# A change to a kernel

A Trainium2 kernel in raw Bass for eight cores. Each change is traced through the code before it is run; then its result is given, and at the end why.

## The inputs

From the reference program:

~~~python
D_MODEL = 2048
BATCH = 1
SEQ = 256
DEPTH = 1
CHUNK = 64
MEM_LEN = 256
Q_BLOCK = 128
TOKEN_BLOCK = 128
EPS = 1e-6
ROPE_THETA = 10000.0
A_WIDTH = D_MODEL // 2
A_HEADS = 8
A_HEAD_DIM = A_WIDTH // A_HEADS
IDX_HEADS = 16
IDX_DIM = 64
TOP_K_MAX = 256
POOL_WIDTH = D_MODEL // 4
POOL_WINDOWS = (2, 4, 8, 16)
POOL_GROUP = POOL_WIDTH // 4
M_WIDTH = D_MODEL // 4
M_HEADS = 4
M_HEAD_DIM = M_WIDTH // M_HEADS
IN_SPLITS = (A_WIDTH, A_WIDTH, A_WIDTH, IDX_HEADS * IDX_DIM, IDX_DIM, IDX_HEADS, POOL_WIDTH, M_WIDTH)
IN_WIDTH = 3 * A_WIDTH + IDX_HEADS * IDX_DIM + IDX_DIM + IDX_HEADS + POOL_WIDTH + M_WIDTH
MIX_WIDTH = A_WIDTH + POOL_WIDTH + M_WIDTH
PEER_HEADS = 8
N_KEYS = 128
N_EXPERTS = N_KEYS * N_KEYS
PEER_TOPK = 16
PEER_KEY_DIM = 256
kernel_name = 'hybrid_dsa_pool_mem_peer_block'
_drawn_inputs = setup_inputs
def setup_inputs(seed: int = 0) -> dict:
    key = jax.random.key(seed)
    ks = jax.random.split(key, 20)
    f32 = jnp.float32
    def nrm(k, shape, scale):
        return jax.random.normal(k, shape, f32) * scale
    def gain(k, shape):
        return 1.0 + 0.02 * jax.random.normal(k, shape, f32)
    L = DEPTH
    return {
        'x': jax.random.normal(ks[0], (BATCH, SEQ, D_MODEL), f32),
        'mem': jax.random.normal(ks[1], (BATCH, MEM_LEN, D_MODEL), f32),
        'attn_norm_gain': gain(ks[2], (L, D_MODEL)),
        'w_in': nrm(ks[3], (L, D_MODEL, IN_WIDTH), D_MODEL ** -0.5),
        'q_norm_gain': gain(ks[4], (L, A_HEAD_DIM)),
        'k_norm_gain': gain(ks[5], (L, A_HEAD_DIM)),
        'pool_w': nrm(ks[6], (L, len(POOL_WINDOWS), POOL_GROUP, POOL_GROUP), POOL_GROUP ** -0.5),
        'pool_scale': gain(ks[7], (L, POOL_WIDTH)),
        'mem_norm_gain': gain(ks[8], (L, D_MODEL)),
        'w_mem_kv': nrm(ks[9], (L, D_MODEL, 2 * M_WIDTH), D_MODEL ** -0.5),
        'mq_norm_gain': gain(ks[10], (L, M_HEAD_DIM)),
        'mk_norm_gain': gain(ks[11], (L, M_HEAD_DIM)),
        'w_out': nrm(ks[12], (L, MIX_WIDTH, D_MODEL), MIX_WIDTH ** -0.5),
        'ffn_norm_gain': gain(ks[13], (L, D_MODEL)),
        'peer_w_q': nrm(ks[14], (L, D_MODEL, PEER_HEADS * PEER_KEY_DIM), D_MODEL ** -0.5),
        'peer_sub_keys_1': nrm(ks[15], (L, N_KEYS, PEER_KEY_DIM // 2), (PEER_KEY_DIM // 2) ** -0.5),
        'peer_sub_keys_2': nrm(ks[16], (L, N_KEYS, PEER_KEY_DIM // 2), (PEER_KEY_DIM // 2) ** -0.5),
        'peer_u': nrm(ks[17], (L, N_EXPERTS, D_MODEL), D_MODEL ** -0.5),
        'peer_v': nrm(ks[18], (L, N_EXPERTS, D_MODEL), 0.5),
    }
def setup_inputs(seed=0):
    import zlib
    import numpy as np
    out = dict(_drawn_inputs(seed))
    spreads = {}
    factors = {'q_norm_gain': 14.053,
     'k_norm_gain': 11.666,
     'mem_norm_gain': 6.411,
     'mq_norm_gain': 6.713,
     'mk_norm_gain': 7.367,
     'pool_scale': 8.0,
     'ffn_norm_gain': 5.012}
    for name, (base, spread) in spreads.items():
        noise = np.random.default_rng([zlib.crc32(name.encode()), seed]).standard_normal(out[name].shape)
        drawn = base * np.exp(spread * noise) if base else spread * noise
        out[name] = jnp.asarray(drawn.astype(out[name].dtype))
    for name, factor in factors.items():
        out[name] = (out[name] * factor).astype(out[name].dtype)
    return out
~~~

## The kernel

This version passes the check below. Parts that the changes do not touch are left out, as marked.

~~~python
from contextlib import ExitStack
import concourse.bass as bass
from concourse import mybir
import numpy as np
F32 = mybir.dt.float32
F32R = mybir.dt.float32r
U32 = mybir.dt.uint32
ALU = mybir.AluOpType
ACT = mybir.ActivationFunctionType
AX_X = mybir.AxisListType.X
CORES = 8
P = 128
D = 2048
S = 256
T = S // CORES
J = P // T
SB = S // P
KT = D // P
C = D // J
EPS = 1e-6
A_HEADS, M_HEADS, IDX_HEADS, DH = 8, 4, 16, 128
POOL_WINDOWS = (2, 4, 8, 16)
PEER_HEADS, N_KEYS, TOPK = 8, 128, 16
N_EXPERTS = N_KEYS * N_KEYS
GROUPS = PEER_HEADS // J
PICKS = GROUPS * TOPK
SHARED = (8, 4)
NOWHERE = 65536.0
SEL_W = T + J * T
HALO = max(POOL_WINDOWS)
OWN = HALO + T
KI_W = 64 + IDX_HEADS
ATT_TOPK = 64
ATT_SCALE = 128.0 ** -0.5
IDX_SCALE = 64.0 ** -0.5
NOT_ADMISSIBLE = -1e38
TAKEN = -3e38
MASKED = -1e30
EARLY = [("ident", P), ("gain_a", KT), ("pad_early", 48)]
SEL = [("sel", SEL_W)]
LATE = [("gain_m", KT), ("adm", S // 64), ("rope_k", SB * 2 * 64), ("rope_q", 2 * 64),
        ("iota", TOPK), ("pool_w", J * P), ("keys", 2 * N_KEYS), ("pad_late", 28)]
SPREAD = [("head_gain", 4 * DH), ("pool_scale", P), ("resid", C)]
WIDTH = dict(EARLY + SEL + LATE + SPREAD)
FIRST, N_EARLY, N_CONST = {}, 0, 0
# ... lines 46 to 48 left out
N_EARLY = FIRST["sel"]
N_LATE, N_SPREAD = FIRST["sel"] + SEL_W, FIRST["head_gain"]
UNITS = []
# ... lines 52 to 57 left out
N_WEIGHTS = len(UNITS)
UNITS += [(f"{_x}{_g}", _i) for _x in "uv" for _g in range(GROUPS) for _i in range(TOPK)]
AT = {u: n for n, u in enumerate(UNITS)}
IS_U = [u[0] in ("u0", "u1") for u in UNITS]
PE_COUNT = [sum(not x for x in IS_U[:n + 1]) for n in range(len(UNITS))]
U_COUNT = [sum(IS_U[:n + 1]) for n in range(len(UNITS))]
UNIT = 2048
SLOTS = 10
EXTRA_BEFORE = {AT["km", 1]: ["ownT", "kz", "kT"], AT["km", 2]: ["x_rows0", "x_rows1"],
                AT["vm", 0]: ["mem_rows0", "mem_rows1"]}
EXTRA = [x for n in sorted(EXTRA_BEFORE) for x in EXTRA_BEFORE[n]]
SLOT_OF, FREED, LOADS = [], [], []
NOT_GATHERED = [SLOTS + EXTRA.index(x) for x in ("mem_rows0", "mem_rows1")]
# ... lines 71 to 86 left out
def build(nc, a, out):
    with ExitStack() as ctx:
        def sb(name, shape, dt=F32):
            return ctx.enter_context(nc.sbuf_tensor(name, shape, dt))[tuple(slice(None) for _ in shape)]
        def sem(name):
            return ctx.enter_context(nc.semaphore(name))
# ... lines 93 to 95 left out
        with ExitStack() as split:
            def sb_split(name, shape):
                return split.enter_context(nc.sbuf_tensor(name, shape, F32R))[tuple(slice(None) for _ in shape)]
# ... lines 99 to 109 left out
        cst = sb("cst", [P, N_CONST])
        w_ki = sb("w_ki", [P, KT, KI_W])
        ownT = sb("ownT", [P, KT, SEL_W])
        spare_b = region_b[:, KT * P:]
        spare_k = kT[:, A_HEADS // 2:, :].rearrange("p h s -> p (h s)")
        def const(name):
            return cst[:, FIRST[name]:FIRST[name] + WIDTH[name]]
# ... lines 117 to 157 left out
        qiT = spare_k[:, 768:1024].rearrange("p (c t) -> p c t", c=2)
        relu = w_ki[:, :, :].rearrange("p k n -> p (k n)")[:, 0:4 * S].rearrange("p (h c s) -> p h c s", h=2, c=2)
        w_ki_spare = w_ki[:, :, :].rearrange("p k n -> p (k n)")[:, 4 * S:4 * S + P]
        score = sb("score", [P, S])
        mbias = kiT
# ... lines 163 to 166 left out
        pool_scale_rows, spread = qr[:, :, :].rearrange("p g d -> p (g d)")[0:J, 0:P], qr[:, :, :].rearrange("p g d -> p (g d)")[0:J, P:2 * P]
        late_rows = w_ki[:, :, :].rearrange("p k n -> p (k n)")[0:J, :]
        gain_f_rows, late_spread = late_rows[:, 0:C], late_rows[:, C:C + P]
        gain_qk = head_gain[:, 2, :]
# ... lines 171 to 186 left out
            def take(n):
                at[0] += n
                return r[:, at[0] - n:at[0]]
            return {
                "qz": take(256), "qT": take(256).rearrange("p (w t) -> p w t", w=2),
                "score": take(256).rearrange("p (w n) -> p w n", w=2),
                "best": take(32).rearrange("p (w k) -> p w k", w=2),
                "where": take(32).bitcast(U32).rearrange("p (w k) -> p w k", w=2),
                "where_f": take(32).rearrange("p (w k) -> p w k", w=2),
                "cand": take(256), "pick": take(16), "at": take(16).bitcast(U32),
                "ab": take(32).bitcast(U32).rearrange("p (w k) -> p w k", w=2),
                "ab_f": take(32).rearrange("p (w k) -> p w k", w=2),
                "sel": take(512).rearrange("p (w k m) -> p w k m", w=2, k=TOPK),
                "i12": take(32).rearrange("p (w k) -> p w k", w=2),
                "e": take(16).bitcast(U32), "g": take(16), "sum": take(1), "inv": take(1),
                "h": take(16), "act": take(16), "w": take(16),
            }
        routed = [routing(g) for g in range(GROUPS)]
        spread_w = [spare_b[:, 512 * (g + 1):512 * (g + 2)].rearrange("p (k t) -> p k t", k=TOPK) for g in range(GROUPS)]
        listed = mem_rows[:, :, :].rearrange("p b d -> p (b d)")
        numbers, place_of = kiz[:, :, :].rearrange("p b f -> p (b f)"), fold[:, 0:PICKS]
        small = kcs[:, :, :, :, :].rearrange("p b n g f -> p (b n g f)")
        expert, found, later = small[:, 0:32], small[:, 32:64].bitcast(U32), small[:, 64:96]
        rank, skipped, kept = small[:, 96:128], small[:, 128:160], small[:, 160:192]
        v_expert, best_rank = small[:, 192:224].bitcast(U32), small[:, 224:240]
        owner, owner_u = small[:, 240:252], small[:, 256:268].bitcast(U32)
        owner_tile_u, owner_row_u = small[:, 272:284].bitcast(U32), small[:, 288:300].bitcast(U32)
        owner_tile, owner_row, shared_w = small[:, 304:316], small[:, 320:332], small[:, 336:348]
        def cols(g):
            return slice(TOPK * (GROUPS - 1 - g), TOPK * (GROUPS - g))
        def shares(g):
            return slice(SHARED[0] * g, SHARED[0] * g + SHARED[g])
        qcs_flat, kidup_flat = qcs[:, :, :, :].rearrange("p n g f -> p (n g f)"), kidup[:, :, :].rearrange("p b f -> p (b f)")
        at_share = [qcs_flat[:, 128 * g:128 * g + SHARED[g] * TOPK].rearrange("p (s k) -> p s k", s=SHARED[g]) for g in range(GROUPS)]
        at_value = [kidup_flat[:, 128 * g:128 * g + SHARED[g] * TOPK].rearrange("p (s k) -> p s k", s=SHARED[g]) for g in range(GROUPS)]
        to_tile = [score[:, :].rearrange("p (s k) -> p s k", s=SHARED[0]),
                   kiT[:, 0:SHARED[1] * TOPK].rearrange("p (s k) -> p s k", s=SHARED[1])]
        to_row = [tmp[:, 0, :].rearrange("p (s r) -> p s r", s=SHARED[0]), tmp[:, 1, 0:SHARED[1] * P].rearrange("p (s r) -> p s r", s=SHARED[1])]
        to_token = [region_b[:, 1024 * i:1024 * (i + 1)] for i in range(2)]
        result = own1
        acc = ctx.enter_context(nc.psum_tensor("acc", [P, 4 * 512], F32))
        bank = [acc[:, i * 512:(i + 1) * 512] for i in range(4)]
        bank += [ctx.enter_context(nc.psum_tensor(f"bank{i}", [P, 512], F32))[:, :] for i in range(4, 8)]
        const_in, late_in = sem("const_in"), sem("late_in")
        x_in = [sem(f"x_in{b}") for b in range(SB)]
        mem_in = [sem(f"mem_in{b}") for b in range(SB)]
        w_ki_in, rows_in = sem("w_ki_in"), sem("rows_in")
        gains_psum, resid_psum, resid_evac = sem("gains_psum"), sem("resid_psum"), sem("resid_evac")
        slot_in = [sem(f"slot_in{i}") for i in range(SLOTS + len(EXTRA))]
        gathered = [None if i in NOT_GATHERED else sem(f"gathered{i}") for i in range(SLOTS + len(EXTRA))]
        pe_used, u_used = sem("pe_used"), sem("u_used")
        ssq_done, var_done, std_done, rstd_done = sem("ssq_done"), sem("var_done"), sem("std_done"), sem("rstd_done")
        masks_done, sel_done = sem("masks_done"), sem("sel_done")
        w_hi_done, w_lo_done, keys_used = sem("w_hi_done"), sem("w_lo_done"), sem("keys_used")
        wki_hi_done, wki_lo_done, xt_hi_done = sem("wki_hi_done"), sem("wki_lo_done"), sem("xt_hi_done")
        xt_psum, xt_evac, own_psum, own_evac = sem("xt_psum"), sem("xt_evac"), sem("own_psum"), sem("own_evac")
        mt_psum, mt_evac = sem("mt_psum"), sem("mt_evac")
        own_in, wi_psum, wi_evac = sem("own_in"), sem("wi_psum"), sem("wi_evac")
        o_ssq_done, o_var_done, o_std = sem("o_ssq_done"), sem("o_var_done"), sem("o_std")
        ki_psum, ki_evac, ki_roped, ki_t, kiT_evac = (sem(x) for x in ("ki_psum", "ki_evac", "ki_roped", "ki_t", "kiT_evac"))
        wi_spread = sem("wi_spread")
        own1_evac, qi_roped, qi_t, qiT_evac = sem("own1_evac"), sem("qi_roped"), sem("qi_t"), sem("qiT_evac")
        idx_psum, idx_relu, score_psum = sem("idx_psum"), sem("idx_relu"), sem("score_psum")
        q_var, q_std, q_roped, q_t, qT_evac = (sem(x) for x in ("q_var", "q_std", "q_roped", "q_t", "qT_evac"))
        k_evac, k_ssq_done, k_var, k_std, k_roped = (sem(x) for x in ("k_evac", "k_ssq_done", "k_var", "k_std", "k_roped"))
        k_t, kT_evac = sem("k_t"), sem("kT_evac")
        logit_psum, logit_shift, prob_exp, sums_ready = (sem(x) for x in ("logit_psum", "logit_shift", "prob_exp", "sums_ready"))
        prob_t, probT_evac, ctx_psum, ctx_evac = sem("prob_t"), sem("probT_evac"), sem("ctx_psum"), sem("ctx_evac")
        qm_ssq_done = sem("qm_ssq_done")
        own2_evac, qm_var, qm_std, qm_ready = sem("own2_evac"), sem("qm_var"), sem("qm_std"), sem("qm_ready")
        own2_t, own2T_evac, pool_psum = sem("own2_t"), sem("own2T_evac"), sem("pool_psum")
        km_ssq_done, km_var, km_std, km_ready = (sem(x) for x in ("km_ssq_done", "km_var", "km_std", "km_ready"))
        km_t, kmT_evac = sem("km_t"), sem("kmT_evac")
        mprob_exp = sem("mprob_exp")
        mprob_t, mprobT_evac, ctxm_psum, ctxm_evac = sem("mprob_t"), sem("mprobT_evac"), sem("ctxm_psum"), sem("ctxm_evac")
        mix_ready, mix_pool, mix_t, mixT_evac = sem("mix_ready"), sem("mix_pool"), sem("mix_t"), sem("mixT_evac")
        h_done, h_ssq_done, h_sum, h_var_done, h_std, hn_done = (sem(x) for x in ("h_done", "h_ssq_done", "h_sum", "h_var_done", "h_std", "hn_done"))
        hn_t, hnT_evac, hrep_psum = sem("hn_t"), sem("hnT_evac"), sem("hrep_psum")
        pq_evac, pq_t, pqT_evac, pkey_psum, pkey_evac = (sem(x) for x in ("pq_evac", "pq_t", "pqT_evac", "pkey_psum", "pkey_evac"))
        experts_ready, pick_shift, pick_exp = sem("experts_ready"), sem("pick_shift"), sem("pick_exp")
        gelu_done, act_ready = sem("gelu_done"), sem("act_ready")
        numbers_done, list_psum, list_evac, v_marked = (sem(x) for x in ("numbers_done", "list_psum", "list_evac", "v_marked"))
        to_token_ready, to_token_used, shared_psum = (sem(x) for x in ("to_token_ready", "to_token_used", "shared_psum"))
        result_done, out_done = sem("result_done"), sem("out_done")
        dve_step = sem("dve_step")
        block = ctx.enter_context(nc.Block())
        place = [ring[:, i, :] for i in range(SLOTS)] + [{
            "ownT": ownT.rearrange("p k n -> p (k n)")[:, 0:UNIT], "kT": kT.rearrange("p h s -> p (h s)"),
            "kz": kz.rearrange("p b d -> p (b d)"),
            "x_rows0": x_rows[:, 0, :], "x_rows1": x_rows[:, 1, :],
            "mem_rows0": mem_rows[:, 0, :], "mem_rows1": mem_rows[:, 1, :]}[x] for x in EXTRA]
        last_use = {"ownT": (pe_used, PE_COUNT[AT["o2", 7]]), "kz": (k_t, 4), "kT": (logit_psum, 1), "x_rows0": (ctx_psum, 8),
                    "x_rows1": (ctx_psum, 8), "mem_rows0": (ctxm_psum, 4), "mem_rows1": (ctxm_psum, 4)}
        def slot(n):
            return place[SLOT_OF[n]]
        def slot_free(engine, n):
            m = FREED[n]
            if m in last_use:
                engine.wait_ge(*last_use[m])
            elif m is not None and IS_U[m]:
                engine.wait_ge(u_used, U_COUNT[m])
            elif m is not None:
                engine.wait_ge(pe_used, PE_COUNT[m])
        def unit_there(engine, n):
            filled = slot_in if n < N_WEIGHTS else gathered
            engine.wait_ge(filled[SLOT_OF[n]], 16 * LOADS[n])
        def quad(j):
            return slice(j * T, (j + 1) * T)
        @block.sync
        def _(sp):
            sp.dma_start(cst[:, 0:N_EARLY], a["c_early"]).then_inc(const_in, 16)
            for b in range(SB):
                sp.dma_start(x_rows[:, b, :], a["x"][b * P:(b + 1) * P, :]).then_inc(x_in[b], 16)
            for n in range(N_WEIGHTS):
                slot_free(sp, n)
                sp.dma_start(slot(n), a["w"][n]).then_inc(slot_in[SLOT_OF[n]], 16)
                if n == 0:
                    sp.dma_start(x_own, a["x_own"]).then_inc(own_in, 16)
                    sp.dma_start(sel, a["sel"]).then_inc(own_in, 16)
                if n == 2:
                    sp.dma_start(w_ki[:, :, :], a["w_ki"].rearrange("p (k n) -> p k n", k=KT)).then_inc(w_ki_in, 16)
                    sp.dma_start(cst[:, N_LATE:N_SPREAD], a["c_late"]).then_inc(late_in, 16)
                    sp.dma_start(head_gain_rows, a["head_gain"]).then_inc(rows_in, 16)
                    sp.dma_start(qr[0:J, :, :], a["pool_scale"].rearrange("j (g d) -> j g d", g=2)).then_inc(rows_in, 16)
                if n == AT["wo", 4]:
                    sp.wait_ge(score_psum, 1)
                    sp.wait_ge(qm_ssq_done, 1)
                    sp.dma_start(late_rows[:, 0:C + P], a["gain_f"]).then_inc(rows_in, 16)
                if n in (5, 6):
                    b = n - 5
                    if b == 0:
                        sp.wait_ge(o_ssq_done, 1)
                        sp.wait_ge(ssq_done, SB)
                    else:
                        sp.wait_ge(own_psum, 6)
                    sp.dma_start(mem_rows[:, b, :], a["mem"][b * P:(b + 1) * P, :]).then_inc(mem_in[b], 16)
            sp.wait_ge(result_done, 1)
            sp.dma_start(out, result[:, :]).then_inc(out_done, 16)
            sp.wait_ge(out_done, 16)
        @block.gpsimd
        def _(pool):
            pool.wait_ge(h_done, 1)
            pool.iota(numbers, [[1, P]], base=0, channel_multiplier=0, allow_small_or_imprecise_dtypes=True)
            pool.iota(place_of, [[P, PICKS]], base=0, channel_multiplier=1, allow_small_or_imprecise_dtypes=True).then_inc(numbers_done, 1)
            for g in range(GROUPS):
                pool.wait_ge(experts_ready, g + 1)
                for k in range(TOPK):
                    n = AT[f"u{g}", k]
                    slot_free(pool, n)
                    pool.indirect_dma_start(
                        out=slot(n), out_offset=None, in_=a["u"],
                        in_offset=bass.IndirectOffsetOnAxis(ap=routed[g]["e"][:, k:k + 1], axis=0),
                    ).then_inc(gathered[SLOT_OF[n]], 16)
            pool.wait_ge(v_marked, 1)
            for g in range(GROUPS):
                for k in range(TOPK):
                    n = AT[f"v{g}", k]
                    at = cols(g).start + k
                    slot_free(pool, n)
                    pool.indirect_dma_start(
                        out=slot(n), out_offset=None, in_=a["v"],
                        in_offset=bass.IndirectOffsetOnAxis(ap=v_expert[:, at:at + 1], axis=0),
                        bounds_check=N_EXPERTS - 1, oob_is_err=False,
                    ).then_inc(gathered[SLOT_OF[n]], 16)
        @block.tensor
        def _(pe):
            mm, tr = nc.tensor.matmul, nc.tensor.transpose
            def used(ins):
                ins.then_inc(pe_used, 1)
            def transpose_x():
                for m in range(8):
                    b, k0 = m // 4, 4 * (m % 4)
                    if m % 4 == 0:
                        pe.wait_ge(x_in[b], 16)
                    if m >= 4:
                        pe.wait_ge(xt_evac, m - 3)
                    for i in range(4):
                        ins = tr(bank[4 + m % 4][:, i * P:(i + 1) * P], x_rows[:, b, (k0 + i) * P:(k0 + i + 1) * P], ident)
                    ins.then_inc(xt_psum, 1)
            def transpose_mem(batches):
                for m in batches:
                    b, k0 = m % 2, 4 * (m // 2)
                    if m < 2:
                        pe.wait_ge(mem_in[b], 16)
                    else:
                        pe.wait_ge(mt_evac, m - 1)
                    for i in range(4):
                        ins = tr(bank[6 + m % 2][:, i * P:(i + 1) * P], mem_rows[:, b, (k0 + i) * P:(k0 + i + 1) * P], ident)
                    ins.then_inc(mt_psum, 1)
            def keys_unit(i):
                for kt in (2 * i, 2 * i + 1):
                    pe.wait_ge(w_lo_done, kt + 1)
                    for b in range(SB):
                        rows = slice(b * P, (b + 1) * P)
                        for x, w in ((XT_hi, w_hi), (XT_hi, w_lo), (XT_lo, w_hi)):
                            for half in range(2):
                                ins = mm(bank[2 * b + half], x[:, kt, rows], w[:, kt % 2, half * 512:(half + 1) * 512],
                                         start=kt == 0 and x is XT_hi and w is w_hi, stop=kt == KT - 1 and x is XT_lo)
                    if kt % 2 == 0:
                        ins.then_inc(keys_used, 1)
                used(ins)
            def own1_unit(kt):
                n = AT["o1", kt]
                unit_there(pe, n)
                for j in range(J):
                    ins = mm(bank[4][quad(j), :], ownT[:, kt, 0:T], slot(n)[:, j * 512:(j + 1) * 512],
                             start=kt == 0, stop=kt == KT - 1)
                used(ins)
            def own2_unit(i):
                n = AT["o2", i]
                if i == 0:
                    pe.wait_ge(own1_evac, 1)
                    pe.wait_ge(wi_evac, 1)
                unit_there(pe, n)
                w = slot(n).rearrange("p (k j n) -> p k j n", k=2, j=J)
                for kk in range(2):
                    kt = 2 * i + kk
                    for j in range(J):
                        mm(bank[4][quad(j), 0:P], ownT[:, kt, 0:T], w[:, kk, j, 0:P], start=kt == 0, stop=kt == KT - 1)
                    for j in range(J):
                        ins = mm(bank[5][quad(j), 0:P], ownT[:, kt, T * (j + 1):T * (j + 2)], w[:, kk, j, P:2 * P],
                                 start=kt == 0, stop=kt == KT - 1)
                used(ins)
            def mem_keys_unit(i):
                n = AT["km", i]
                if i == 0:
                    pe.wait_ge(k_evac, 4)
                    pe.wait_ge(mt_evac, 8)
                unit_there(pe, n)
                w = slot(n).rearrange("p (k n) -> p k n", k=4)
                for kk in range(4):
                    kt = 4 * i + kk
                    for b in range(SB):
                        ins = mm(bank[b], memT[:, kt, b * P:(b + 1) * P], w[:, kk, :], start=kt == 0, stop=kt == KT - 1)
                used(ins)
            pe.wait_ge(const_in, 16)
            transpose_x()
            pe.wait_ge(xt_evac, 8)
            pe.wait_ge(own_in, 32)
            for j in range(J):
                ins = mm(bank[4][quad(j), :], sel[:, 0:T], x_own[:, j * C:(j + 1) * C], start=True, stop=True)
            ins.then_inc(resid_psum, 1)
            keys_unit(0)
            pe.wait_ge(sel_done, 1)
            for m in range(6):
                if m >= 2:
                    pe.wait_ge(own_evac, m - 1)
                for i, k in enumerate(range(3 * m, min(3 * m + 3, KT))):
                    ins = mm(bank[6 + m % 2][:, i * SEL_W:(i + 1) * SEL_W], x_own[:, k * P:(k + 1) * P], sel_r, start=True, stop=True)
                ins.then_inc(own_psum, 1)
            pe.wait_ge(wki_lo_done, 1)
            for k in range(KT):
                mm(bank[5][:, 0:S], w_ki_split[:, k, :], XT_hi[:, k, :], start=k == 0, stop=False)
                ins = mm(bank[5][:, 0:S], w_ki_split[:, k, :], XT_lo[:, k, :], start=False, stop=k == KT - 1)
            ins.then_inc(ki_psum, 1)
            pe.wait_ge(own_evac, 6)
            pe.wait_ge(resid_evac, 1)
            own1_unit(0)
            own1_unit(1)
            for i in range(1, 8):
                keys_unit(i)
                own1_unit(2 * i)
                own1_unit(2 * i + 1)
                if i == 1:
                    pe.wait_ge(ki_evac, 1)
                    for b in range(SB):
                        ins = mm(bank[5][:, S + b * 64:S + (b + 1) * 64], score[:, b * P:(b + 1) * P], fold, start=True, stop=True)
                    ins.then_inc(ki_psum, 1)
                    pe.wait_ge(rows_in, 32)
                    mm(bank[6], spread, head_gain_rows, start=True, stop=True)
                    mm(bank[7][:, 0:P], spread, pool_scale_rows, start=True, stop=True).then_inc(gains_psum, 1)
                if i == 2:
                    pe.wait_ge(ki_roped, 1)
                    for b in range(SB):
                        ins = tr(bank[6][:, b * P:(b + 1) * P], kidup[:, b, :], ident)
                    ins.then_inc(ki_t, 1)
                if i >= 4:
                    pe.wait_ge(kiT_evac, 1)
                    transpose_mem(range(2 * i - 8, 2 * i - 6))
            pe.wait_ge(ki_evac, 2)
            for k in range(KT):
                for j in range(J):
                    ins = mm(bank[5][quad(j), 384:388], ownT[:, k, 0:T], w_ki[:, k, 64 + 4 * j:68 + 4 * j],
                             start=k == 0, stop=k == KT - 1)
            ins.then_inc(wi_psum, 1)
            for i in range(3):
                own2_unit(i)
            mem_keys_unit(0)
            pe.wait_ge(qi_roped, 1)
            pe.wait_ge(mt_evac, 8)
            for c in range(2):
                ins = tr(bank[6][:, c * P:(c + 1) * P], qir[:, c * P:(c + 1) * P], ident)
            ins.then_inc(qi_t, 1)
            own2_unit(3)
            pe.wait_ge(qiT_evac, 1)
            pe.wait_ge(kiT_evac, 1)
            for hh in range(2):
                for c in range(2):
                    ins = mm(bank[6 + hh][:, c * S:(c + 1) * S], qiT[64 * hh:64 * hh + 64, c, :], kiT[64 * hh:64 * hh + 64, :],
                             start=True, stop=True)
            ins.then_inc(idx_psum, 1)
            own2_unit(4)
            pe.wait_ge(idx_relu, 2)
            pe.wait_ge(wi_spread, 1)
            for c in range(2):
                for hh in range(2):
                    ins = mm(bank[2][:, 0:S], wi_s[:, 2 * c + hh, :], relu[:, hh, c, :], start=c + hh == 0, stop=c + hh == 2)
            ins.then_inc(score_psum, 1)
            pe.wait_ge(q_roped, 1)
            for g in range(2):
                ins = tr(bank[7][:, g * P:(g + 1) * P], qr[:, g, :], ident)
            ins.then_inc(q_t, 1)
            pe.wait_ge(qT_evac, 1)
            for m in range(4):
                b, h0 = m // 2, 4 * (m % 2)
                pe.wait_ge(k_roped, b + 1)
                if m >= 2:
                    pe.wait_ge(kT_evac, m - 1)
                for h in range(4):
                    ins = tr(bank[6 + m % 2][:, h * P:(h + 1) * P], kz[:, b, (h0 + h) * P:(h0 + h + 1) * P], ident)
                ins.then_inc(k_t, 1)
            pe.wait_ge(kT_evac, 4)
            for g in range(2):
                for j in range(J):
                    ins = mm(bank[6][quad(j), g * S:(g + 1) * S], qT[:, g, quad(j)], kT[:, 4 * g + j, :], start=True, stop=True)
            ins.then_inc(logit_psum, 1)
            for i in range(5, 8):
                own2_unit(i)
            mem_keys_unit(1)
            pe.wait_ge(prob_exp, 2)
            for st in range(SB):
                for g in range(2):
                    ins = tr(bank[6][:, st * S + g * P:st * S + (g + 1) * P], prob[:, g, st * P:(st + 1) * P], ident)
            ins.then_inc(prob_t, 1)
            pe.wait_ge(qm_ready, 1)
            pe.wait_ge(own2_evac, 2)
            tr(bank[7][:, 0:P], qmz, ident)
            tr(bank[7][:, P:2 * P], dz, ident).then_inc(own2_t, 1)
            pe.wait_ge(probT_evac, 2)
            for m in range(8):
                if m == 1:
                    pe.wait_ge(own2T_evac, 2)
                    pe.wait_ge(late_in, 16)
                    for j in range(J):
                        ins = mm(bank[7][quad(j), 2 * P:3 * P], dT[:, quad(j)], pool_w[:, j, :], start=True, stop=True)
                    ins.then_inc(pool_psum, 1)
                    pe.wait_ge(mix_pool, 1)
                if m >= 2:
                    pe.wait_ge(ctx_evac, m - 1)
                for i in range(2):
                    k = 2 * m + i
                    for st in range(SB):
                        ins = mm(bank[6 + m % 2][:, i * S:(i + 1) * S], x_rows[:, st, k * P:(k + 1) * P], probT[:, st, :],
                                 start=st == 0, stop=st == SB - 1)
                ins.then_inc(ctx_psum, 1)
            def values_unit(i):
                n = AT["v", i]
                unit_there(pe, n)
                pe.wait_ge(ctx_evac, i + 1)
                w = slot(n).rearrange("p (k n) -> p k n", k=2)
                for kk in range(2):
                    kt = 2 * i + kk
                    for g in range(2):
                        for j in range(J):
                            ins = mm(bank[2 + g][quad(j), 0:P], ctxT[:, kt, g * P + j * T:g * P + (j + 1) * T],
                                     w[:, kk, (4 * g + j) * P:(4 * g + j + 1) * P], start=kt == 0, stop=kt == KT - 1)
                used(ins)
            pe.wait_ge(k_evac, 4)
            mem_keys_unit(2)
            for i in range(2):
                values_unit(i)
            mem_keys_unit(3)
            for i in range(2, 7):
                values_unit(i)
            for b in range(SB):
                pe.wait_ge(km_ready, b + 1)
                for h in range(M_HEADS):
                    ins = tr(bank[6 + b][:, h * P:(h + 1) * P], kmz[:, b, h * P:(h + 1) * P], ident)
                ins.then_inc(km_t, 1)
            values_unit(7)
            pe.wait_ge(kmT_evac, 2)
            for j in range(J):
                ins = mm(bank[6][quad(j), 0:S], qmT[:, quad(j)], kmT[:, j, :], start=True, stop=True)
            ins.then_inc(logit_psum, 1)
            pe.wait_ge(mix_ready, 2)
            for i in range(3):
                ins = tr(bank[4][:, i * P:(i + 1) * P], mix[:, i, :], ident)
            ins.then_inc(mix_t, 1)
            pe.wait_ge(mprob_exp, 1)
            for st in range(SB):
                ins = tr(bank[7][:, st * P:(st + 1) * P], probm[:, st * P:(st + 1) * P], ident)
            ins.then_inc(mprob_t, 1)
            pe.wait_ge(mprobT_evac, 2)
            for m in range(4):
                if m >= 2:
                    pe.wait_ge(ctxm_evac, m - 1)
                for i in range(4):
                    k = 4 * m + i
                    for st in range(SB):
                        ins = mm(bank[6 + m % 2][:, i * P:(i + 1) * P], mem_rows[:, st, k * P:(k + 1) * P], probmT[:, st, :],
                                 start=st == 0, stop=st == SB - 1)
                ins.then_inc(ctxm_psum, 1)
            pe.wait_ge(mixT_evac, 1)
            for i in range(4):
                n = AT["vm", i]
                unit_there(pe, n)
                pe.wait_ge(ctxm_evac, i + 1)
                w = slot(n).rearrange("p (k n) -> p k n", k=4)
                for kk in range(4):
                    kt = 4 * i + kk
                    for j in range(J):
                        ins = mm(bank[4][quad(j), 0:P], ctxmT[:, kt, quad(j)], w[:, kk, j * P:(j + 1) * P],
                                 start=kt == 0, stop=kt == KT - 1)
                used(ins)
            pe.wait_ge(rows_in, 48)
            pe.wait_ge(ctxm_evac, 4)
            mm(bank[7], late_spread, gain_f_rows, start=True, stop=True).then_inc(gains_psum, 1)
            for kt in range(KT):
                n = AT["wo", kt]
                if kt == 2:
                    pe.wait_ge(mix_ready, 3)
                    tr(bank[6][:, 0:P], mix[:, 3, :], ident).then_inc(mix_t, 1)
                if kt == 3 * J:
                    pe.wait_ge(mixT_evac, 2)
                unit_there(pe, n)
                for j in range(J):
                    ins = mm(bank[5][quad(j), :], mixT[:, kt, :], slot(n)[:, j * C:(j + 1) * C], start=kt == 0, stop=kt == KT - 1)
                used(ins)
            pe.wait_ge(h_ssq_done, 1)
            mm(bank[6][:, 0:1], tmask4[:, :, :].rearrange("p j t -> p (j t)"), h_ssq, start=True, stop=True).then_inc(h_sum, 1)
            pe.wait_ge(hn_done, 1)
            for c in range(J):
                ins = tr(bank[7][:, c * P:(c + 1) * P], hn[:, c * P:(c + 1) * P], ident)
            ins.then_inc(hn_t, 1)
            pe.wait_ge(hnT_evac, 1)
            for g in range(GROUPS):
                for i in range(8):
                    n = AT[f"wq{g}", i]
                    unit_there(pe, n)
                    w = slot(n).rearrange("p (k n) -> p k n", k=2)
                    for kk in range(2):
                        kt = 2 * i + kk
                        for j in range(J):
                            ins = mm(bank[4][quad(j), 0:2 * P] if g == 0 else bank[6][quad(j), 0:2 * P],
                                     hnT[:, kt % J, T * (kt // J):T * (kt // J + 1)],
                                     w[:, kk, j * 2 * P:(j + 1) * 2 * P], start=kt == 0, stop=kt == KT - 1)
                    used(ins)
                r = routed[g]
                pe.wait_ge(pq_evac, g + 1)
                for w in range(2):
                    ins = tr(bank[7][:, w * P:(w + 1) * P], r["qz"][:, w * P:(w + 1) * P], ident)
                ins.then_inc(pq_t, 1)
                pe.wait_ge(pqT_evac, g + 1)
                for w in range(2):
                    ins = mm(bank[7][:, 2 * P + w * P:2 * P + (w + 1) * P], r["qT"][:, w, :], keys[:, w, :], start=True, stop=True)
                ins.then_inc(pkey_psum, 1)
                if g == 0:
                    for j in range(J):
                        if j == 0:
                            pe.wait_ge(masks_done, 1)
                        ins = mm(bank[j], rep[:, j, :, :].rearrange("p r t -> p (r t)"), hn, start=True, stop=True)
                    ins.then_inc(hrep_psum, 1)
                if g + 1 < GROUPS:
                    pe.wait_ge(pkey_evac, g + 1)
            pe.wait_ge(experts_ready, GROUPS)
            for m in range(8):
                if m >= 3:
                    pe.wait_ge(list_evac, m - 2)
                for i in range(4):
                    at = 4 * m + i
                    ins = tr(bank[(4, 6, 7)[m % 3]][:, i * P:(i + 1) * P], expert[:, at:at + 1].to_broadcast([P, P]), ident)
                ins.then_inc(list_psum, 1)
            pe.wait_ge(list_evac, 8)
            for s in range(SHARED[0]):
                pe.wait_ge(to_token_ready, s + 1)
                mm(bank[4], to_row[0][:, s, :], to_token[s % 2][:, 512:1024], start=s == 0, stop=s == SHARED[0] - 1)
                mm(bank[6], to_row[0][:, s, :], to_token[s % 2][:, 0:512], start=s == 0, stop=False).then_inc(to_token_used, 1)
            for g in range(GROUPS):
                pe.wait_ge(act_ready, g + 1)
                for k in range(TOPK):
                    n = AT[f"v{g}", k]
                    unit_there(pe, n)
                    for c in range(J):
                        ins = mm(bank[5][quad(c), :], spread_w[g][:, k, :], slot(n)[:, c * C:(c + 1) * C],
                                 start=g == 0 and k == 0, stop=g == GROUPS - 1 and k == TOPK - 1)
                    used(ins)
# ... lines 673 to 679 left out
        def _(act):
            def run(dst, src, function, **more):
                return nc.scalar.activation(dst, src, function, **more)
            def row_squares(rows, arrived, first, scratch):
                for b in range(SB):
                    act.wait_ge(arrived[b], 16)
                    if first + b:
                        act.wait_ge(ssq_done, first + b)
                    run(scratch, rows[:, b, :], ACT.Square, accum_out=ssq[:, first + b:first + b + 1]).then_inc(ssq_done, 1)
            def row_std(first):
                act.wait_ge(var_done, first // SB + 1)
                run(rstd[:, first:first + SB], var[:, first:first + SB], ACT.Sqrt).then_inc(std_done, 1)
            def split_keys_unit(i):
                n = AT["k", i]
                unit_there(act, n)
                for kk in range(2):
                    if i and kk == 0:
                        act.wait_ge(keys_used, i)
                    if i and kk == 1:
                        act.wait_ge(pe_used, PE_COUNT[AT["k", i - 1]])
                    run(w_hi[:, kk, :], slot(n)[:, kk * 1024:(kk + 1) * 1024], ACT.Copy).then_inc(w_hi_done, 1)
            def evac_mem(m):
                b, k0 = m % 2, 4 * (m // 2)
                act.wait_ge(mt_psum, m + 1)
                act.wait_ge(mt_evac, m)
                for i in range(4):
                    ins = run(memT[:, k0 + i, b * P:(b + 1) * P], bank[6 + m % 2][:, i * P:(i + 1) * P], ACT.Copy,
                              scale=gain_m[:, k0 + i:k0 + i + 1])
                ins.then_inc(mt_evac, 1)
# ... lines 709 to 726 left out
            act.wait_ge(w_ki_in, 16)
            run(w_ki_split[:, :, 0:64], w_ki[:, :, 0:64], ACT.Copy).then_inc(wki_hi_done, 1)
            row_std(0)
            split_keys_unit(1)
            act.wait_ge(ki_psum, 1)
            run(score, bank[5][:, 0:S], ACT.Copy).then_inc(ki_evac, 1)
            split_keys_unit(2)
            act.wait_ge(ki_psum, 2)
            act.wait_ge(rstd_done, 1)
            for b in range(SB):
                ins = run(kiz[:, b, :], bank[5][:, S + b * 64:S + (b + 1) * 64], ACT.Copy, scale=rstd[:, b:b + 1])
            ins.then_inc(ki_evac, 1)
            split_keys_unit(3)
            act.wait_ge(ki_t, 1)
# ... lines 741 to 751 left out
            run(own1, bank[4], ACT.Copy).then_inc(own1_evac, 1)
            act.wait_ge(wi_psum, 1)
            run(wi, bank[5][:, 384:388], ACT.Copy, scale=IDX_HEADS ** -0.5).then_inc(wi_evac, 1)
            for b in range(SB):
# ... lines 756 to 797 left out
            def sums_evac(m):
                act.wait_ge(ctx_psum, m + 1)
                act.wait_ge(ctx_evac, m)
                for i in range(2):
                    k = 2 * m + i
                    ins = run(ctxT[:, k, :], bank[6 + m % 2][:, i * S:(i + 1) * S], ACT.Copy, scale=gain_a[:, k:k + 1])
                ins.then_inc(ctx_evac, 1)
# ... lines 805 to 870 left out
        def _(dve):
            steps = [0]
            tt, ts, stt, red = nc.vector.tensor_tensor, nc.vector.tensor_scalar, nc.vector.scalar_tensor_tensor, nc.vector.tensor_reduce
            def link(ins):
                steps[0] += 1
                ins.then_inc(dve_step, 1)
                dve.wait_ge(dve_step, steps[0])
            def variance(dst, sums, n):
                return ts(dst, sums, 1.0 / n, EPS, ALU.mult, ALU.add)
            def row_rstd(first):
                cols = slice(first, first + SB)
                dve.wait_ge(ssq_done, first + SB)
                variance(var[:, cols], ssq[:, cols], D).then_inc(var_done, 1)
                dve.wait_ge(std_done, first // SB + 1)
                nc.vector.reciprocal(rstd[:, cols], rstd[:, cols]).then_inc(rstd_done, 1)
                dve.wait_ge(rstd_done, first // SB + 1)
            def evac_mem(m):
                b, k0 = m % 2, 4 * (m // 2)
                dve.wait_ge(mt_psum, m + 1)
                if m:
                    dve.wait_ge(mt_evac, m)
                tt(memT[:, k0:k0 + 4, b * P:(b + 1) * P], bank[6 + m % 2].rearrange("p (k s) -> p k s", k=4),
                   gain_m[:, k0:k0 + 4].unsqueeze(2).to_broadcast([P, 4, P]), ALU.mult).then_inc(mt_evac, 1)
            def split_keys_unit(i):
                n = AT["k", i]
                for kk in range(2):
                    dve.wait_ge(w_hi_done, 2 * i + kk + 1)
                    tt(w_lo[:, kk, :], slot(n)[:, kk * 1024:(kk + 1) * 1024], w_hi[:, kk, :], ALU.subtract).then_inc(w_lo_done, 1)
            def rope(dst, z, cos, sin, heads, half, tA, tB):
                step_a = tt(tA, z, cos, ALU.mult)
                link(tt(tB, z, sin, ALU.mult))
                a3, b3, d3 = (v.rearrange("p (h g f) -> p h g f", g=2, f=half) for v in (tA_flat[0], tB_flat[0], dst))
                tt(d3[:, :, 0, :], a3[:, :, 0, :], b3[:, :, 1, :], ALU.subtract)
                return tt(d3[:, :, 1, :], a3[:, :, 1, :], b3[:, :, 0, :], ALU.add)
# ... lines 905 to 924 left out
            for m in range(6):
                n = min(3, KT - 3 * m)
                dve.wait_ge(own_psum, m + 1)
                tt(ownT[:, 3 * m:3 * m + n, :], bank[6 + m % 2][:, 0:n * SEL_W].rearrange("p (k s) -> p k s", k=n),
                   gain_a[:, 3 * m:3 * m + n].unsqueeze(2).to_broadcast([P, n, SEL_W]), ALU.mult).then_inc(own_evac, 1)
            row_rstd(0)
            dve.wait_ge(wki_hi_done, 1)
            tt(w_ki_split[:, :, 64:128], w_ki[:, :, 0:64], w_ki_split[:, :, 0:64], ALU.subtract).then_inc(wki_lo_done, 1)
            split_keys_unit(1)
            split_keys_unit(2)
# ... lines 935 to 944 left out
            link(tt(gain_qk, head_gain[:, 2, :], head_gain[:, 3, :], ALU.mult))
            dve.wait_ge(ki_evac, 2)
            z4 = kiz[:, :, :].rearrange("p b (g f) -> p b g f", g=2)
            tA = tmp[:, 0, 0:P].rearrange("p (b g f) -> p b g f", b=SB, g=2)
# ... lines 949 to 1025 left out
            def sums_evac(m):
                dve.wait_ge(ctx_psum, m + 1)
                if m:
                    dve.wait_ge(ctx_evac, m)
                tt(ctxT[:, 2 * m:2 * m + 2, :], bank[6 + m % 2].rearrange("p (k s) -> p k s", k=2),
                   gain_a[:, 2 * m:2 * m + 2].unsqueeze(2).to_broadcast([P, 2, S]), ALU.mult).then_inc(ctx_evac, 1)
# ... lines 1032 to 1066 left out
            def best_eight(lists, half):
                cols = slice(8 * half, 8 * half + 8)
                for values, best, where in lists:
                    ins = nc.vector.max(best[:, cols], values)
                link(ins)
                for values, best, where in lists:
                    ins = nc.vector.max_index(where[:, cols], best[:, cols], values)
                link(ins)
                if half == 0:
                    for values, best, where in lists:
                        ins = nc.vector.match_replace(values, best[:, cols], values, TAKEN)
                    link(ins)
# ... lines 1079 to 1099 left out
            def dots(g, first, end):
                for k in range(first, end):
                    n = AT[f"u{g}", k]
                    unit_there(dve, n)
                    stt(slot(n), slot(n), 1.0, acc[:, :], ALU.mult, ALU.mult, accum_out=routed[g]["h"][:, k:k + 1]).then_inc(u_used, 1)
            def find_last(g):
                for half in range(2):
                    at = slice(cols(g).start + 8 * half, cols(g).start + 8 * half + 8)
                    ins = nc.vector.max_index(found[:, at], expert[:, at], listed[:, 0:P * cols(g).stop])
                link(ins)
# ... lines 1110 to 1145 left out
            def weights(g):
                r = routed[g]
                dve.wait_ge(pick_exp, g + 1)
                link(nc.vector.reciprocal(r["inv"], r["sum"]))
                dve.wait_ge(gelu_done, g + 1)
                link(stt(r["w"], r["act"], r["inv"], r["g"], ALU.mult, ALU.mult))
                link(tt(at_value[g], at_share[g], r["w"].unsqueeze(1).to_broadcast([P, SHARED[g], TOPK]), ALU.mult))
                link(red(shared_w[:, shares(g)], at_value[g], AX_X, ALU.add))
                link(tt(r["w"], r["w"], kept[:, cols(g)], ALU.mult))
                tt(spread_w[g], tmask[:, :].unsqueeze(1).to_broadcast([P, TOPK, T]), r["w"].unsqueeze(2).to_broadcast([P, TOPK, T]), ALU.mult)
                link(tt(to_row[g], to_row[g], shared_w[:, shares(g)].unsqueeze(2).to_broadcast([P, SHARED[g], P]), ALU.mult))
            def spread_share(g, s):
                n = to_tile[g].shape[2]
                at = to_token[s % 2] if g == 0 else to_token[s // 2][:, s % 2 * 512:(s % 2 + 1) * 512]
                if g == 0 and s >= 2:
                    dve.wait_ge(to_token_used, s - 1)
                if g == 1 and s % 2 == 0:
                    dve.wait_ge(to_token_used, SHARED[0])
                tt(at.rearrange("p (k t) -> p k t", k=n), to_tile[g][:, s, :].unsqueeze(2).to_broadcast([P, n, T]),
                   tmask[:, :].unsqueeze(1).to_broadcast([P, n, T]), ALU.mult).then_inc(to_token_ready, 1)
            def add_shared(g):
                if g == 0:
                    dve.wait_ge(to_token_used, SHARED[0])
                else:
                    dve.wait_ge(shared_psum, 1)
                tt(spread_w[g], spread_w[g], bank[4 if g == 0 else 6].rearrange("p (k t) -> p k t", k=TOPK), ALU.add).then_inc(act_ready, 1)
# ... lines 1172 to 1196 left out
def constants():
    pos = np.arange(S, dtype=np.float32)
    def rope(half):
        inv = (np.float32(10000.0) ** (-np.arange(half, dtype=np.float32) / np.float32(half))).astype(np.float32)
        ang = (pos[:, None] * inv[None, :]).astype(np.float32)
        return np.stack([np.cos(ang), np.sin(ang)], axis=1).astype(np.float32)
# ... lines 1203 to 1210 left out
    def by_rows(x):
        return x.reshape(SB, P, -1).transpose(1, 0, 2).reshape(P, -1)
    cores = []
    for c in range(CORES):
# ... lines 1215 to 1218 left out
        cores.append({
            "ident": np.eye(P, dtype=np.float32), "sel": sel, "adm": np.tile(adm, (P, 1)),
            "rope_k": by_rows(rope_a), "rope_q": np.tile(rope_a[own].reshape(T, -1), (J, 1)),
            "pad_early": np.zeros((P, 48), np.float32), "pad_late": np.zeros((P, 28), np.float32),
            "iota": np.tile(np.arange(TOPK, dtype=np.float32), (P, 1)),
        })
    return cores
def weight_units(w_in, w_mem, w_out, w_q):
    q, k, v, qi, ki, wi, pu, qm = np.split(w_in, np.cumsum([1024, 1024, 1024, 1024, 64, 16, 512])[:7], axis=1)
    def tiles(w):
        return w.reshape(KT, P, -1)
    def blocks(w, n):
        return tiles(w).reshape(KT, P, J, n)
    q4 = tiles(q).reshape(KT, P, 2, J, DH).transpose(0, 1, 3, 2, 4).reshape(KT, P, J, 2 * DH)
    o1 = np.concatenate([q4, blocks(qi, 256)], axis=3).reshape(KT, P, UNIT)
    o2 = np.concatenate([blocks(qm, DH), blocks(pu, DH)], axis=3).reshape(KT, P, 1024)
    def pack(t):
        n = UNIT // t.shape[2]
        return t.reshape(KT // n, n, P, -1).transpose(0, 2, 1, 3).reshape(KT // n, P, UNIT)
    parts = {"k": pack(tiles(k)), "o1": o1, "o2": pack(o2), "km": pack(tiles(w_mem[:, :512])), "vm": pack(tiles(w_mem[:, 512:])),
             "v": pack(tiles(v)), "wo": tiles(w_out), "wq0": pack(tiles(w_q[:, :1024])), "wq1": pack(tiles(w_q[:, 1024:]))}
    w_ki = np.concatenate([ki, wi], axis=1).reshape(KT, P, KI_W).transpose(1, 0, 2).reshape(P, KT * KI_W)
    return np.stack([parts[name][i] for name, i in UNITS[:N_WEIGHTS]]), w_ki
def kernel(**inputs):
    import concourse.bacc as bacc
    from concourse.bass_utils import run_bass_kernel_spmd as run
    x = {k: np.asarray(v) for k, v in inputs.items()}
    w, w_ki = weight_units(x["w_in"][0], x["w_mem_kv"][0], x["w_out"][0], x["peer_w_q"][0])
    rows = x["x"][0]
    def by_k(g):
        return g.reshape(KT, P).T
    spread = np.repeat(np.eye(J, dtype=np.float32), T, axis=1)
    rows_of = {
        "head_gain": np.tile(np.concatenate([x[g][0] for g in ("q_norm_gain", "k_norm_gain", "mq_norm_gain", "mk_norm_gain")]), (J, 1)),
# ... lines 1253 to 1259 left out
    }
    shared = {"x": rows, "mem": x["mem"][0], "w": w, "w_ki": w_ki, "u": x["peer_u"][0], "v": x["peer_v"][0], **rows_of}
    shared = {k: np.ascontiguousarray(v) for k, v in shared.items()}
    maps = []
# ... lines 1264 to 1272 left out
    aps = {n: nc.dram_tensor(f"in_{n}", v.shape, F32, kind="ExternalInput").ap() for n, v in maps[0].items()}
    out = nc.dram_tensor("out_h", (P, C), F32, kind="ExternalOutput").ap()
# ... lines 1275 to 1279 left out
~~~

## The check

Each version is built for the chip and then run in the instruction-level simulator with its race detector on. The run must end, and the outputs must be finite and agree with the reference within bounds. A version can fail by a data race, a semaphore race, a deadlock, NaN or inf, wrong values, a read of memory that it has not written, or a refusal by the build. The simulator fills memory that was never written with NaN and refuses most reads of bytes that still belong to an earlier tile.

## Change 1, to the kernel above

~~~diff
--- before.py
+++ after.py
@@ -419,6 +419,15 @@
                     for b in range(SB):
                         ins = mm(bank[b], memT[:, kt, b * P:(b + 1) * P], w[:, kk, :], start=kt == 0, stop=kt == KT - 1)
                 used(ins)
+            def index_weights(tiles):
+                if tiles[0] == 0:
+                    pe.wait_ge(ki_evac, 2)
+                for k in tiles:
+                    for j in range(J):
+                        ins = mm(bank[5][quad(j), 384:388], ownT[:, k, 0:T], w_ki[:, k, 64 + 4 * j:68 + 4 * j],
+                                 start=k == 0, stop=k == KT - 1)
+                if tiles[-1] == KT - 1:
+                    ins.then_inc(wi_psum, 1)
             pe.wait_ge(const_in, 16)
             transpose_x()
             pe.wait_ge(xt_evac, 8)
@@ -463,12 +472,7 @@
                 if i >= 4:
                     pe.wait_ge(kiT_evac, 1)
                     transpose_mem(range(2 * i - 8, 2 * i - 6))
-            pe.wait_ge(ki_evac, 2)
-            for k in range(KT):
-                for j in range(J):
-                    ins = mm(bank[5][quad(j), 384:388], ownT[:, k, 0:T], w_ki[:, k, 64 + 4 * j:68 + 4 * j],
-                             start=k == 0, stop=k == KT - 1)
-            ins.then_inc(wi_psum, 1)
+                    index_weights(range(4 * i - 16, 4 * i - 12))
             for i in range(3):
                 own2_unit(i)
             mem_keys_unit(0)
~~~

### Trace

1. The diff by hunk.
 - Hunk 1 adds `index_weights(tiles)`. It holds `pe.wait_ge(ki_evac, 2)` when `tiles[0] == 0`, the matmuls into `bank[5][quad(j), 384:388]` from `ownT[:, k, 0:T]` and `w_ki[:, k, 64 + 4 * j:68 + 4 * j]`, and the `wi_psum` increment when `tiles[-1] == KT - 1`.
 - Hunk 2 deletes the same wait, loop and increment after the `for i in range(1, 8)` loop, and calls `index_weights(range(4 * i - 16, 4 * i - 12))` under `if i >= 4:`, after `transpose_mem`.

2. Tile coverage. `KT` is 2048 // 128 = 16.
 - i = 4 gives range(0, 4), i = 5 gives range(4, 8), i = 6 gives range(8, 12) and i = 7 gives range(12, 16).
 - All sixteen k appear once, in ascending order.
 - `start=k == 0` holds only in the i = 4 call and `stop=k == KT - 1` only in the i = 7 call.
 - `tiles[0] == 0` is true for i = 4 alone, and `tiles[-1] == 15` for i = 7 alone, so `wi_psum` rises once, by 1. Its consumer `act.wait_ge(wi_psum, 1)` needs exactly that.
 - `ins` is local to the function and is bound by the loops before it is used. At i = 7 it is the matmul for k = 15, j = 3, the same instruction that carried the increment before.

3. Does a foreign matmul disturb the accumulation group, which now stays open from i = 4 to i = 7? The PSUM page of the Trainium skill says a first matmul clears the written bits of its whole 2 KiB bank on the quadrants it writes, so any `start=True` into bank 5 in between would destroy the partial sums.
 - Issued between the pieces at i = 5, 6 and 7: `keys_unit(i)` writes `bank[2 * b + half]`, which is banks 0 to 3.
 - `own1_unit(2 * i)` and `own1_unit(2 * i + 1)` write `bank[4][quad(j), :]`.
 - `transpose_mem` writes `bank[6 + m % 2]`, banks 6 and 7.
 - The i == 1 fold matmuls into bank 5 columns 256 to 383 and the i == 2 transposes into bank 6 were issued earlier.
 - `own2_unit(0)`, which writes `bank[5][quad(j), 0:P]`, comes after the loop and waits for `wi_evac`.
 No other matmul touches bank 5 while the group is open. Within the group the four j go to partitions 0-31, 32-63, 64-95 and 96-127, so each `start` at k = 0 clears only its own quadrant. The sums survive.

4. Do the start flags at k = 0 harm results still wanted in bank 5? Columns 0:256 hold the ki product and columns 256:384 the folded ki. The clear affects bits, not data, and both groups ended with `stop`. The data are read by `run(score, bank[5][:, 0:S], ...)` and by `run(kiz[:, b, :], bank[5][:, S + b * 64:...], ...)`, and the second read carries the second `ki_evac` increment. The wait for 2 precedes the first matmul, so both reads have completed.

5. Can PE now collide with another engine on bank 5? Two engines in one bank and quadrant at once is an error, even at disjoint columns.
 - The ScalarE reads of the ki results end at `ki_evac` = 2, which the i = 4 call awaits.
 - The next printed reader, `run(wi, bank[5][:, 384:388], ...)`, waits for `wi_psum`, raised by the last matmul. Matmuls complete in program order, so all 64 are finished by then.
 - During i = 4 to 7 the printed evacuations read banks 6 and 7 (`evac_mem`). `run(own1, bank[4], ...)` reads bank 4.
 - The early `transpose_x` use of banks 4 to 7 was drained under `pe.wait_ge(xt_evac, 8)`.
 Lines 741 to 751 and 949 to 1025 are left out, so an unseen bank 5 reader there cannot be named. In the printed code every result put in bank 5 by i = 4 has its reader accounted for.

6. Can the earlier `ki_evac` wait form a cycle? At i = 4 PE has already passed `pe.wait_ge(kiT_evac, 1)`. The evacuation into `kiT` follows `ki_t`, which PE raises at i == 2 after `ki_roped`. The rope works on `kiz` after `dve.wait_ge(ki_evac, 2)`. So `ki_evac` is at 2 before `kiT_evac` can reach 1, and the added wait never blocks. ScalarE raises it between `split_keys_unit(2)` and `split_keys_unit(3)`, which need only key units before 4.

7. Are the operands ready at the earlier place?
 - `ownT` is filled by the six DVE multiplies that raise `own_evac`, and PE passed `pe.wait_ge(own_evac, 6)` before `own1_unit(0)`.
 - `w_ki` comes from one DMA under `w_ki_in`. ScalarE waits for 16 and raises `wki_hi_done`, DVE waits for that and raises `wki_lo_done`, and PE waits for `wki_lo_done` before the ki matmuls. The chain orders the DMA before every new read. Columns 64 to 79 arrive in that same DMA, and semaphore 16 means all of it landed.

8. Does anything overwrite those operands during i = 4 to 7?
 - `relu` lies over the first 1024 columns of `w_ki`, and is filled after `idx_psum`, which PE raises after the loop.
 - The `gain_f` DMA into `late_rows` waits for `score_psum`, later still.
 - The `ownT` slot is reloaded only under `EXTRA_BEFORE[AT["km", 1]]`, and the reads end no later than before, since the i = 7 piece sits exactly where the old block stood.
 - The writer of `w_ki_spare` is in left-out lines. It covers flat columns 1024 to 1151, which overlap k = 12 to 14. Those reads belong to the i = 7 piece, at the old program point, so nothing there moves.
 Every read is at its old place or earlier, which only lengthens the distance to a later writer.

9. Semaphore counts elsewhere. `index_weights` does not call `used`, so `pe_used` keeps its `PE_COUNT` values for slot reuse. `mt_psum`, `keys_used` and `ki_psum` are unaffected. The operands, shapes and quadrant placement of each matmul are those of the removed block: 128 rows, 32 output partitions at 0, 32, 64 or 96, four columns. No new form reaches the builder.

10. Does the ScalarE or DVE queue depend on PE reaching something sooner? The pieces at i = 4, 5 and 6 add 16 matmuls each ahead of the next `keys_unit`, and they wait on nothing beyond step 6. PE reaches `keys_unit(5)` later in time but under the same conditions. The `mt_evac` and `keys_used` handshakes are indifferent to the delay.

11. Weighing. No fault was found. The riskiest new access is the open accumulation in bank 5 across three rounds of other matmuls, closed by those rounds writing only banks 0 to 4, 6 and 7, and by `pe.wait_ge(wi_evac, 1)` in `own2_unit(0)`. Collision with the ki reads is closed by `pe.wait_ge(ki_evac, 2)`. The forecast is a pass with unchanged values, since each sum keeps its order over k.

Verdict before the run: it passes the check (chance of passing: 95 in 100).

### Result

The version passed the check. It also gave the right result on a Trainium2 chip.

## Why change 1 passed

A near version failed with a data race:

~~~text
PsumBankConflict: PSUM bank conflict (core 0): Activation READ(bank5) and the earlier PE WRITE(bank5) both use PSUM bank 5, partitions 0-31, and nothing orders them: the earlier instruction is PE instruction #117 and engine Activation is only synchronized with PE instructions through #108.
Prior Instruction I-624 :  PE Matmult out=[dt.float32@bank5_set+384:[[512, 32], [1, 4]]] in=[dt.float32@w_ki_set+144:[[1280, 128], [1, 4]], dt.float32@ownT_set+160:[[2560, 128], [1, 32]]] start_tensor_calc=False stop_tensor_calc=False tile_size=(128, 32) tile_position=(0, 0) 
[cut]
~~~

From that version to this one:

~~~diff
--- before.py
+++ after.py
@@ -388,9 +388,4 @@
             def own1_unit(kt):
                 n = AT["o1", kt]
-                for j in range(J):
-                    ins = mm(bank[5][quad(j), 384:388], ownT[:, kt, 0:T], w_ki[:, kt, 64 + 4 * j:68 + 4 * j],
-                             start=kt == 0, stop=kt == KT - 1)
-                if kt == KT - 1:
-                    ins.then_inc(wi_psum, 1)
                 unit_there(pe, n)
                 for j in range(J):
@@ -425,4 +420,13 @@
                         ins = mm(bank[b], memT[:, kt, b * P:(b + 1) * P], w[:, kk, :], start=kt == 0, stop=kt == KT - 1)
                 used(ins)
+            def index_weights(tiles):
+                if tiles[0] == 0:
+                    pe.wait_ge(ki_evac, 2)
+                for k in tiles:
+                    for j in range(J):
+                        ins = mm(bank[5][quad(j), 384:388], ownT[:, k, 0:T], w_ki[:, k, 64 + 4 * j:68 + 4 * j],
+                                 start=k == 0, stop=k == KT - 1)
+                if tiles[-1] == KT - 1:
+                    ins.then_inc(wi_psum, 1)
             pe.wait_ge(const_in, 16)
             transpose_x()
@@ -469,5 +473,5 @@
                     pe.wait_ge(kiT_evac, 1)
                     transpose_mem(range(2 * i - 8, 2 * i - 6))
-            pe.wait_ge(ki_evac, 2)
+                    index_weights(range(4 * i - 16, 4 * i - 12))
             for i in range(3):
                 own2_unit(i)
~~~

The move could most easily have broken at PSUM bank 5. ScalarE still reads that bank while the `i` loop runs: `run(score, bank[5][:, 0:S], ACT.Copy)` and the two `kiz` copies, the last of which raises `ki_evac` to 2. The new matmuls write columns 384:388 of the same bank. Disjoint columns give no protection: the PSUM page of the Trainium skill says two engines on one bank and quadrant collide whatever the address, and the message applies the same rule.

What keeps it right is `if tiles[0] == 0: pe.wait_ge(ki_evac, 2)`, run at `i == 4` before the first of the 64 matmuls; the later pieces follow it on the same engine. At `i == 4` PE has also passed its waits for `ki_roped` and `kiT_evac`, which by step 6 already imply that count, so the later place gives the same order and the wait states it.

The near version put these matmuls in `own1_unit(kt)` with no such wait, so they began at `own1_unit(0)`, before the loop. Its message names a PE write at `bank5_set+384` with `w_ki_set+144`. With 80 elements per k, 144 is k = 1, column 64, so j = 0, the matmul of `own1_unit(1)`. ScalarE's bank 5 read was synchronized with PE only through #108, and that write was #117. The read is the `score` copy: PE issues 32 + 4 + 24 + 16 + 32 = 108 transposes and matmuls up to the one that raises `ki_psum` to 1, and that copy waits only for this count. The near version kept `pe.wait_ge(ki_evac, 2)` only after the loop, too late for any of them.

The trace in hindsight. The forecast was right. Step 5 decided it, with step 4: the `ki_evac` wait precedes the first of the moved bank 5 writes and `wi_psum` follows the last of them. Step 3 rightly kept foreign `start=True` matmuls out of the open group. Step 8 is loose in one place: "which overlap k = 12 to 14" is true of the tiles but not of all "those reads". Flat columns 1024 to 1151 at 80 per k touch k = 12 (960 to 1039), 13 and 14 (1120 to 1199), and the matmuls read columns 64 to 79 of each: 1024 to 1039, 1104 to 1119, 1184 to 1199. So the reads overlap for k = 12 and 13 only; the conclusion stands. Step 5's doubt about unseen bank 5 readers, and step 8's about the unseen `w_ki_spare` writer, rested on left-out lines; the pass settles both.

To carry over. When matmuls move earlier into a PSUM bank that another engine still evacuates, check that the wait for that evacuation moves ahead of the first of them, even where the columns are disjoint.
